# A change to a kernel

A Trainium2 kernel in raw Bass. Each change is traced through the code before it is run; then its result is given, and at the end why.

## The inputs

From the reference program:

~~~python
D_MODEL = 1024
BATCH = 1
SEQ = 256
DEPTH = 1
DEC_BATCH = 8
DEC_SEQ = 8
PAST_LEN = 2048
PAGE_SIZE = 128
D_CONF = D_MODEL
CONF_KERNEL = 31
D_SSM = D_MODEL
SSM_HEAD_DIM = 64
SSM_HEADS = D_SSM // SSM_HEAD_DIM
SSM_GROUPS = 2
SSM_HPG = SSM_HEADS // SSM_GROUPS
SSM_STATE = 128
SSM_CONV = 4
SSD_CHUNK = 128
XBC_DIM = D_SSM + 2 * SSM_GROUPS * SSM_STATE
D_MIX = D_CONF + D_SSM
IN_COLS = 2 * D_CONF + D_SSM + XBC_DIM + SSM_HEADS
MOE_GROUPS = 4
EXPERTS_PER_GROUP = 8
N_EXPERTS = MOE_GROUPS * EXPERTS_PER_GROUP
TOP_K_INNER = 2
D_EXPERT = D_MODEL // 2
EPS = 1e-6
kernel_name = 'hymba_conformer_ssd_hmoe_step'
~~~

The reference program's inputs, by name, type and shape:

~~~text
x_prompt: float32 [1, 256, 1024]
x_sample: float32 [8, 8, 1024]
state_conf_conv: float32 [1, 8, 30, 1024]
state_ssm_conv: float32 [1, 8, 3, 1536]
state_ssm: float32 [1, 8, 16, 64, 128]
ln_mix: float32 [1, 1024]
w_in: float32 [1, 1024, 4624]
conf_dw_w: float32 [1, 31, 1024]
conf_dw_b: float32 [1, 1024]
conf_ln_g: float32 [1, 1024]
conf_ln_b: float32 [1, 1024]
ssm_conv_w: float32 [1, 4, 1536]
ssm_conv_b: float32 [1, 1536]
ssm_dt_bias: float32 [1, 16]
ssm_a_log: float32 [1, 16]
ssm_d: float32 [1, 16]
ssm_norm_g: float32 [1, 1024]
w_out: float32 [1, 2048, 1024]
ln_ffn: float32 [1, 1024]
router_group_w: float32 [1, 1024, 4]
router_group_b: float32 [1, 4]
router_expert_w: float32 [1, 4, 1024, 8]
router_expert_b: float32 [1, 4, 8]
expert_w_gate: float32 [1, 32, 1024, 512]
expert_w_up: float32 [1, 32, 1024, 512]
expert_w_down: float32 [1, 32, 512, 1024]
ln_final: float32 [1024]
~~~

## The kernel

This version passes the check below. Parts that the changes do not touch are left out, as marked.

~~~python
from contextlib import ExitStack
import concourse.bass as bass
from concourse import mybir
ALU = mybir.AluOpType
ACT = mybir.ActivationFunctionType
AX = mybir.AxisListType
F32 = mybir.dt.float32
I32 = mybir.dt.int32
P = 128
D = 1024
KD = D // P
TP = 256
NB, TB = 8, 8
TS = NB * TB
T = TP + TS
TILES = [(0, 128), (128, 128), (256, 64)]
NC = D // P
KW = 31
HIST = KW - 1
SW = 4
SH = SW - 1
H, HD, NS, G = 16, 64, 128, 2
XBC = D + 2 * G * NS
XC_N = XBC // P
C_UA, C_UB, C_Z, C_X, C_DT = 0, D, 2 * D, 3 * D, 3 * D + XBC
SEQ_W = HIST + TB
U_W = HIST + TP + NB * SEQ_W
XSEQ_W = SH + TB
X_W = SH + TP + NB * XSEQ_W
# ... lines 30 to 47 left out
EXPERT = expert_units()
E_AT = {unit: j for j, unit in enumerate(EXPERT)}
R_DWB, R_LNG, R_LNB, R_NG, N_PAR = KW, KW + 1, KW + 2, KW + 3, KW + 4
def bank_jobs():
    jobs = [(("xt", r, q), "dve") for r in range(3) for q in range(2)]
    for half in range(2):
        own = range(4 * half, 4 * half + 4)
        jobs += [(("in", "b", c), "act") for c in own]
        if half == 0:
            jobs += [(("par",), "act"), (("spar",), "act")]
            jobs += [(("cst", h, q), "act") for h in range(2) for q in range(2)]
        jobs += [(("in", "a", c), "act") for c in own]
    jobs += [(("in", "dt", 0), "act")]
    for c in range(XC_N):
        jobs += [(("in", "x", c), "act")]
        if c == 0:
            jobs += [(("dtT",), "act")]
        if c == 1:
            jobs += [(("ut", q), "act") for q in range(2)] + [(("us", q), "act") for q in range(2)]
    def z(c):
        return [(("in", "z", c), "act")]
    def scan_a(r):
        own = [(("xT", r, q), "dve") for q in range(2)] + [(("bc", r), "dve"), (("ac", r), "act")]
        return own + [(("seg", r, q), "act") for q in range(4)]
# ... lines 72 to 83 stand in the diff
        jobs += [(("h0T", b, 0), "act"), (("h0T", b, 1), "dve")]
    jobs += [(("yos",), "dve"), (("yoT",), "dve")]
    for c in range(2):
        jobs += [(("sts", c, q), "dve") for q in range(2)]
    jobs += [((name,), "act") for name in ("rms4", "rms14", "rms", "rms1")]
    for c in range(2, NC):
        jobs += [(("sts", c, q), "dve") for q in range(2)]
    jobs += [(("out", 0, q), "dve") for q in range(2)] + [(("out", 1, 0), "dve")]
    jobs += [(("h2", 0, q), "dve") for q in range(2)] + [(("out", 1, 1), "dve")]
    jobs += [(("h2", 1, q), "dve") for q in range(2)] + [(("outs",), "dve")]
    jobs += [(("lg",), "dve")] + [(("h2", 2, q), "dve") for q in range(2)]
    jobs += [(("lg2",), "dve"), (("rank",), "dve"), (("first",), "dve"), (("slots",), "dve")]
    return jobs
JOBS = bank_jobs()
J = {name: n for n, (name, _) in enumerate(JOBS)}
N_CONV = J[("xT", 0, 0)]
OUT_JOBS = [("out", r, q) for r in range(2) for q in range(2)] + [("outs",)]
def bank_table():
    aside = {J[("h0T", 0, 0)]: [("yos",)], J[("sts", 0, 0)]: OUT_JOBS, J[("h2", 0, 0)]: [("lg",)]}
    until = {name: J[name] + 1 for name in (("yos",), ("lg",))}
    until.update({name: len(JOBS) for name in OUT_JOBS})
    banks, prev, last, held, own = [], [], {}, {}, {}
    b = -1
    for n, (name, _) in enumerate(JOBS):
        for wide in aside.get(n, []):
            k = 3 + OUT_JOBS.index(wide) if wide in OUT_JOBS else (b + 1) % 8
            while held.get(k, 0) > n:
                k = (k + 1) % 8
            own[wide], held[k] = k, until[wide]
            b = k
        if name in own:
            k = own[name]
        else:
            b = (b + 1) % (6 if n < N_CONV else 8)
            while held.get(b, 0) > n:
                b = (b + 1) % 8
            k = b
        banks.append(k)
        prev.append(last.get(k))
        last[k] = n
    return banks, prev
BANK, PREV = bank_table()
def moe_jobs():
    tokens = lambda i: [("tokens", (i, h), "xgt", 2 * i + h + 1) for h in range(2)]
    down = lambda i: [("down", 2 * i + j, "yo", 2 * i + j + 1) for j in range(2)]
    jobs = tokens(0)
    for i in range(NE // 2):
        jobs += [("gate", 2 * i + j, "hid", 2 * i + j + 1) for j in range(2)]
        jobs += tokens(i + 1) if i + 1 < NE // 2 else []
        jobs += down(i - 1) if i else []
        jobs += [("hidden", i, "hidt", i + 1)]
    return jobs + down(NE // 2 - 1)
# ... lines 136 to 141 left out
def build(nc, A, O):
    hn_dram = nc.dram_tensor("hn_scratch", (T, D), F32).ap()
    with ExitStack() as ctx:
# ... lines 145 to 147 left out
        def S(name):
            if name not in sems:
                sems[name] = ctx.enter_context(nc.semaphore("s_" + name))
            return sems[name]
        bank = [ctx.enter_context(nc.psum_tensor(f"bank{i}", [P, 512], F32)) for i in range(8)]
# ... lines 153 to 157 left out
        rb = sb("region_b", [P, XC_N * X_W])
        zz = sb("zz", [P, NC, T])
        xcx = sb("xcx", [P, XC_N * (T + TS)])
        vv, yt = (vy[:, NC * T * i:NC * T * i + NC * T].rearrange("p (c t) -> p c t", c=NC) for i in range(2))
        xc = xcx[:, 0:XC_N * T].rearrange("p (c t) -> p c t", c=XC_N)
        xs = xcx[:, XC_N * T:].rearrange("p (c t) -> p c t", c=XC_N)
        flat = lambda t: t[:, :, :].rearrange("p c t -> p (c t)")
        zf, vf, xcf, yf = flat(zz), vy[:, 0:NC * T], xcx[:, 0:XC_N * T], vy[:, NC * T:]
        ident = sb("ident", [P, P])
        masks = sb("masks", [P, 5 * P])
        tri, later, before, ones = (masks[:, P * i:P * i + P] for i in range(4))
# ... lines 169 to 172 left out
        spar = sb("spar", [P, XC_N, SW + 1])
# ... lines 174 to 178 left out
        ssq = sb("ssq", [P, 8])
# ... lines 180 to 187 left out
        ht = ra[:, NC * U_W:].rearrange("p (k t) -> p k t", k=KD)
        xb = rb[:, :].rearrange("p (c t) -> p c t", c=XC_N)
        xb_seq = xb[:, :, SH + TP:].rearrange("p c (b w) -> p c b w", b=NB)
        pst, sst, sstate = yf[0:N_PAR, 0:D], zf[0:SW + 1, 0:XBC], vf[0:NB * SH, 0:XBC]
# ... lines 192 to 194 left out
        usc = vv[:, :, TP:T]
        tmp = xtf[:, 0:XC_N * TS]
# ... lines 197 to 199 left out
        xtail_rows = yf[0:SH, 0:XBC]
        dtr = yf[0:H, 1600:1600 + T + TS]
        xdt = [ring[:, 0, 2 * D:3 * D], rb[:, D:2 * D]]
        xdt2 = rb[:, 2 * D:2 * D + 512]
        bm = rb[:, 2560:3072].rearrange("p (b n) -> p b n", b=NB // 2)
        bt = [xtf[:, 2816:3072], rb[:, 3072:3328]]
        bt2 = rb[:, 3584:3712]
        cbm2 = rb[:, 3712:3776]
        cbm = [xs[:, 4 * r:4 * r + 4, :].rearrange("p c t -> p (c t)").rearrange("p (g i) -> p g i", g=G)
               for r in range(2)]
        seg = [ra[:, H * P * r:H * P * r + H * P].rearrange("p (h i) -> p h i", h=H) for r in range(2)]
        seg2 = ra[:, 4096:4608].rearrange("p (h i) -> p h i", h=H // G)
        yob = ra[:, 4096:4608]
        h0t = [ra[:, D * i:D * i + D] for i in range(2)]
        smask = [ring[:, 5, H * P * r:H * P * r + H * P].rearrange("p (h i) -> p h i", h=H) for r in range(2)]
        smask2 = xtf[:, 2304:2816].rearrange("p (h i) -> p h i", h=H // G)
        xw = [ring[:, 4, D * r:D * r + D] for r in range(2)]
        xw2 = xtf[:, 2304:2816]
        cm = ring[:, 4, 2 * D:2 * D + G * 576].rearrange("p (g x) -> p g x", g=G)
        eb = ring[:, 0, 0:D].rearrange("p (c i) -> p c i", c=NC)
        hp = ring[:, 0, D:2 * D].rearrange("p (c n) -> p c n", c=NC)
        hpt = ring[:, 0, 2 * D:3 * D].rearrange("p (c n) -> p c n", c=NC)
        xcs = ring[:, 0, 3 * D + T:3 * D + T + 5 * P]
        lnr = ring[:, 0, 3 * D:3 * D + T]
        dtk2, dta2, eat, dte2 = (dt2[:, i, :] for i in range(4))
# ... lines 225 to 231 stand in the diff
        hn = vy[:, 0:3 * D].rearrange("p (r d) -> p r d", r=3)
        xgt = zf[:, 0:D].rearrange("p (k s) -> p k s", k=KD)
        xgt_more = zf[:, 0:512].rearrange("p (k s) -> p k s", k=KD)
        hidt = xcx[:, 4096:4608].rearrange("p (k s) -> p k s", k=4)
        hidt_more = xcx[:, 4096:4352].rearrange("p (k s) -> p k s", k=4)
        own_half = [slice(CAP * b, CAP * b + CAP) for b in range(2)]
        sil = [ra[own_half[b], UNIT:UNIT + 512] for b in range(2)]
        hid = [ra[own_half[b], UNIT + 512:UNIT + 1024] for b in range(2)]
        yo = zf[:, D:2 * D]
        yo_more = [zf[0:CAP, 512:1024], zf[0:CAP, 2048:2560]]
        wr = zf[:, 2048:2048 + KD * 36].rearrange("p (k n) -> p k n", k=KD)
        rbias = zf[:, 2336:2372]
        gfin, gfin_few = ra[:, 0:D], ra[:, D:D + 512]
        y_rows, y_few, junk = (vy[:, D:3 * D].rearrange("p (r d) -> p r d", r=2), vy[:, 3 * D:3 * D + 512],
                               vy[:, 3 * D + 512:4 * D])
        at = [UNIT]
        def moe(n):
            at[0] += n
            assert at[0] <= NC * U_W + KD * T
            return ra[:, at[0] - n:at[0]]
        r3 = lambda t: t.rearrange("p (r n) -> p r n", r=3)
        lg = r3(moe(3 * 36))
        ee = moe(2 * 3 * NE).rearrange("p (o u e) -> p o u e", o=2, u=3)
# ... lines 255 to 292 left out
        def bc(ap, shape):
            return ap.to_broadcast(shape)
# ... lines 295 to 302 left out
        free = {"act": S("act_read"), "dve": S("dve_read")}
        def take(pe, *name):
            n = J[name]
# ... lines 306 to 308 left out
        def got(eng, *name):
            eng.wait_ge(filled, J[name] + 1)
            return bank[BANK[J[name]]]
        def read_of(name):
            n = J[name]
            return free[JOBS[n][1]], RANK[n] + 1
        def after_read(eng, *name):
            eng.wait_ge(*read_of(name))
# ... lines 317 to 341 left out
        def _(sp_):
# ... lines 343 to 353 left out
            def slot_free(n):
                if n >= R:
                    old = UNITS[n - R]
                    if old == "o3":
                        sp_.wait_ge(filled, J[("outs",)] + 1)
                    elif old[0] == "o":
                        sp_.wait_ge(S("wo_used"), int(old[1]) + 1)
                    else:
                        sp_.wait_ge(filled, J[last[old]] + 1)
# ... lines 363 to 393 left out
            sp_.wait_ge(filled, J[("seg", 1, 3)] + 1)
# ... lines 395 to 399 left out
            sp_.wait_ge(filled, J[("yos",)] + 1)
            load_unit(n_o0 + 1)
            sp_.wait_ge(S("v_norm"), 1)
# ... lines 403 to 413 left out
            sp_.wait_ge(filled, J[("sts", NC - 1, 1)] + 1)
# ... lines 415 to 422 left out
            sp_.wait_ge(filled, J[("lg2",)] + 1)
# ... lines 424 to 471 left out
        def _(pool):
            own = [0]
            def link(ins):
                own[0] += 1
                ins.then_inc(S("pool_own"), 1)
                pool.wait_ge(S("pool_own"), own[0])
            pool.memset(rst[:, :], 1.0)
            link(pool.memset(ssq[:, :], 0.0))
            pool.memset(ssq[:, 7:8], EPS).then_inc(S("eps"), 1)
# ... lines 481 to 485 left out
            link(pool.memset(xb[:, :, 0:SH], 0.0))
# ... lines 487 to 504 left out
            w4 = lambda w, k, n: bc(w[:, 0:n, k:k + 1].unsqueeze(3), [P, n, NB, TB])
            acc = xtf[:, 512:1024].rearrange("p (c b t) -> p c b t", c=NC, b=NB)
            tmp4 = tmp[:, 0:NC * TS].rearrange("p (c b t) -> p c b t", c=NC, b=NB)
            def gate(c):
                a_, s_ = uac[c % 2], sig[c % 4]
                after_read(pool, "in", "a", c)
# ... lines 511 to 514 left out
            def tap(k):
# ... lines 516 to 522 left out
                pool.wait_ge(filled, J[("us", 1)] + 1)
                out = vv[:, :, TP:T].rearrange("p c (b t) -> p c b t", b=NB)
# ... lines 525 to 535 left out
            pool.wait_ge(filled, J[("in", "x", 3)] + 1)
            link(pool.memset(cm, 0.0))
            pool.wait_ge(S("dta"), 1)
            pool.tensor_tensor(smask2, bc(laterb[:, :].unsqueeze(1), [P, H // G, TS]),
                               bc(dta2.unsqueeze(2), [P, H // G, TS]), ALU.mult).then_inc(S("smask2"), 1)
            pool.wait_ge(filled, J[("in", "x", 7)] + 1)
            for r in range(2):
                pool.tensor_tensor(smask[r], bc(later[:, :].unsqueeze(1), [P, H, P]),
                                   bc(dta[:, r, :].unsqueeze(2), [P, H, P]), ALU.mult).then_inc(S("smask"), 1)
            after_read(pool, "in", "x", XC_N - 1)
            pool.tensor_copy(xb_seq[:, :, :, SH:], xs[:, :, :].rearrange("p c (b t) -> p c b t", b=NB))                .then_inc(S("xs_moved"), 1)
            pool.wait_ge(S("xs_moved"), 1)
            acc = xc[:, :, TP:T].rearrange("p c (b t) -> p c b t", b=NB)
            tmp4 = tmp.rearrange("p (c b t) -> p c b t", c=XC_N, b=NB)
            pool.wait_ge(S("u_out"), 16 * (1 + NB))
            link(pool.tensor_tensor(acc, xb_seq[:, :, :, 0:TB], w4(spar, 0, XC_N), ALU.mult))
            link(pool.tensor_tensor(acc, acc, w4(spar, SW, XC_N), ALU.add))
            for k in range(1, SW):
                link(pool.tensor_tensor(tmp4, xb_seq[:, :, :, k:k + TB], w4(spar, k, XC_N), ALU.mult))
# ... lines 555 to 560 left out
            for r in range(2):
                pool.wait_ge(S("dte"), r + 1)
                after_read(pool, "xT", r, 1)
                pool.tensor_tensor(xw[r].rearrange("p (h c) -> p h c", h=H),
                                   xdt[r].rearrange("p (h c) -> p h c", h=H),
                                   bc(dte[:, r, :].unsqueeze(2), [P, H, HD]), ALU.mult).then_inc(S("xw"), 1)
# ... lines 567 to 591 left out
            pool.wait_ge(filled, J[("outs",)] + 1)
# ... lines 593 to 625 left out
        def _(pe):
# ... lines 627 to 635 left out
            def project(name, unit, c):
# ... lines 637 to 641 left out
                for k in range(KD):
                    ins = pe.matmul(pt[0:m, 0:T], w[:, k, :], ht[:, k, :], start=k == 0, stop=k == KD - 1)
                ins.then_inc(filled, 1)
            def parameters_T():
# ... lines 646 to 652 left out
                for c in range(XC_N):
# ... lines 654 to 673 left out
            for c in range(XC_N):
                project(("in", "x", c), f"x{c // 4}", c % 4)
                if c == 0:
                    after_read(pe, "in", "dt", 0)
# ... lines 678 to 683 left out
                    pe.wait_ge(S("glu"), NC)
                    for q in range(2):
                        pt = take(pe, "ut", q)
                        for k in range(4):
                            ins = pe.transpose(pt[0:HIST, P * k:P * k + P], u[:, 4 * q + k, TP:TP + HIST],
                                               ident[:, :])
                        ins.then_inc(filled, 1)
                    for q in range(2):
                        pt = take(pe, "us", q)
                        for k in range(4):
                            ins = pe.transpose(pt[0:TS, P * k:P * k + P], usc[:, 4 * q + k, :], ident[:, :])
                        ins.then_inc(filled, 1)
            def chunk_sums(name, chunks):
                pt = take(pe, name)
                for i, chunk in enumerate(chunks):
                    j = 32 * (i % 4)
                    ins = pe.matmul(pt[j:j + 32, 0:T], ones[:, 0:32], chunk, start=i < 4, stop=i >= len(chunks) - 4)
                ins.then_inc(filled, 1)
            def total(name, quarters):
                after_read(pe, name + "4")
                pe.matmul(take(pe, name)[:, 0:T], ones[:, :], quarters, start=True, stop=True).then_inc(filled, 1)
            def z_tile(c):
                project(("in", "z", c), f"z{c // 4}", c % 4)
# ... lines 707 to 716 stand in the diff
                for g in range(G):
                    ins = pe.matmul(pt[:, 256 + P * g:256 + P * g + P], xc[:, NC + g, tt], xc[:, NC + G + g, tt],
                                    start=True, stop=True)
                ins.then_inc(filled, 1)
                pe.wait_ge(S("dta"), 1)
                pt = take(pe, "ac", r)
                pe.matmul(pt[:, 0:H], later[:, :], dta[:, r, :], start=True, stop=True).then_inc(filled, 1)
                pe.wait_ge(S("smask"), r + 1)
                for q in range(4):
                    pt = take(pe, "seg", r, q)
                    for k in range(4):
                        ins = pe.matmul(pt[:, P * k:P * k + P], smask[r][:, 4 * q + k, :], tri[:, :],
                                        start=True, stop=True)
                    ins.then_inc(filled, 1)
            def scan_b(r):
                pe.wait_ge(S("mdone"), r + 1)
                for q in range(2):
                    pt = take(pe, "yd", r, q)
                    for k in range(4):
                        for hh in range(2):
                            hd = 2 * (4 * q + k) + hh
                            ins = pe.matmul(pt[64 * hh:64 * hh + 64, P * k:P * k + P],
                                            xdt[r][:, HD * hd:HD * hd + HD], seg[r][:, hd, :],
# ... lines 740 to 776 left out
                    pt = take(pe, "eb2", g)
                    for k in range(8):
                        ins = pe.matmul(pt[64 * (k % 2):64 * (k % 2) + 64, NB * (k // 2):NB * (k // 2) + NB],
                                        bc(dta2[half(g), k:k + 1], [TS, HD]), bmask[half(g), :],
                                        start=True, stop=True)
                    ins.then_inc(filled, 1)
            z_tile(0)
            z_tile(1)
            after_read(pe, "in", "x", XC_N - 1)
            for q in range(3):
                pt = take(pe, "xtail", q)
                for k in range(4):
                    ins = pe.transpose(pt[0:SH, P * k:P * k + P], xb[:, 4 * q + k, TP:TP + SH], ident[:, :])
                ins.then_inc(filled, 1)
            for q in range(3):
                pt = take(pe, "xs", q)
                for k in range(4):
                    ins = pe.transpose(pt[0:TS, P * k:P * k + P], xs[:, 4 * q + k, :], ident[:, :])
                ins.then_inc(filled, 1)
            z_tile(2)
            pe.wait_ge(S("conv"), NC)
            pe.wait_ge(S("conv_s"), 1)
            chunk_sums("mean4", [vv[:, c, :] for c in range(NC)])
            z_tile(3)
# ... lines 801 to 809 stand in the diff
                for k in range(4):
                    for hh in range(2):
                        hd = 2 * (4 * q + k) + hh
# ... lines 813 to 818 stand in the diff
            after_read(pe, "st", 0, 1)
            for q in range(2):
                pt = take(pe, "hpT", q)
# ... lines 822 to 829 stand in the diff
                for k in range(4):
# ... lines 831 to 837 stand in the diff
                pt = take(pe, "yds", g)
                for k in range(8):
                    ins = pe.matmul(pt[64 * (k % 2):64 * (k % 2) + 64, TS * (k // 2):TS * (k // 2) + TS],
                                    xdt2[half(g), HD * k:HD * k + HD], seg2[half(g), k, :], start=True, stop=True)
                ins.then_inc(filled, 1)
            pe.wait_ge(S("h0_in0"), 64)
            pe.wait_ge(S("h0_in1"), 64)
            pe.wait_ge(S("cm"), 1)
            yos = take(pe, "yos")
            def states_T(b):
                for q in range(2):
                    pt = take(pe, "h0T", b, q)
                    for k in range(4):
                        ins = pe.transpose(pt[:, P * k:P * k + P], h0[4 * q + k][:, b, :], ident[:, :])
                    ins.then_inc(filled, 1)
            states_T(0)
            for b in range(NB):
                if b + 1 < NB:
                    states_T(b + 1)
                for g in range(G):
                    after_read(pe, "h0T", b, g)
                    ins = pe.matmul(yos[half(g), :], cm[:, g, TS * b:TS * b + TS], h0t[b % 2][:, 512 * g:512 * g + 512],
                                    start=b == 0, stop=b == NB - 1)
                ins.then_inc(S("yos_b") if b < NB - 1 else filled, 1)
            after_read(pe, "yos")
# ... lines 863 to 876 left out
            def out_rows(c, r, q):
                w = landed(pe, f"o{c // 4}").rearrange("p (c n) -> p c n", c=4)[:, c % 4, 512 * q:512 * q + 512]
                mix = vv[:, c, toks(r)] if c < NC else yt[:, c - NC, toks(r)]
                dst = ob[2 * r + q][:, :] if r < 2 else ob[4][64 * q:64 * q + 64, :]
                return pe.matmul(dst, mix, w, start=c == 0, stop=c == 2 * NC - 1)
            for c in range(2 * NC - 4):
# ... lines 883 to 893 left out
                if c == 2:
                    pe.wait_ge(S("ysq"), 1)
                    chunk_sums("rms4", [sq[:, k, :] for k in range(4)])
                    chunk_sums("rms14", [sq[:, 4 + k, :] for k in range(4)])
                if c == 3:
                    total("rms", rs[:, 0, :])
                    total("rms1", rs[:, 1, :])
# ... lines 901 to 915 left out
            def logits(pt, r):
                t0, n = TILES[r]
                after_read(pe, "h2", r, 1)
# ... lines 919 to 974 left out
            after_read(pe, "slots")
# ... lines 976 to 1033 left out
            yo_of = [yo[:, 512 * q:512 * q + 512] for q in range(2)]
            def combine_most(i):
                pe.wait_ge(S("places"), i + 1)
                pe.wait_ge(S("yo"), 2 * i + 2)
# ... lines 1038 to 1070 left out
            with pe.If(over > CAP):
                pe.wait_ge(S("yo"), NE)
# ... lines 1073 to 1091 left out
            pe.wait_ge(S("yo"), NE - 1)
# ... lines 1093 to 1095 left out
            pe.wait_ge(S("yo"), NE)
# ... lines 1097 to 1101 left out
        def _(act):
            act.wait_ge(S("eps"), 1)
            for r, (t0, n) in enumerate(TILES):
                act.wait_ge(S(f"x_in{r}"), 16)
                act.activation(yf[0:n, D:2 * D], xt[0:n, r, :], ACT.Square, accum_out=ssq[0:n, r:r + 1])\
                    .then_inc(S("sq"), 1)
                act.wait_ge(S("sq"), r + 1)
            act.activation(rst[:, 0:3], ssq[:, 0:3], ACT.Sqrt, scale=1.0 / D, bias=ssq[:, 7:8]).then_inc(S("rt"), 1)
# ... lines 1110 to 1127 left out
            for c in range(XC_N):
                ins = act.activation(xb_seq[:, c, :, 0:SH],
# ... lines 1130 to 1157 left out
            for c in range(XC_N):
                pt = got(act, "in", "x", c)
                act.activation(xb[:, c, SH:SH + TP], pt[:, 0:TP], ACT.Copy)
# ... lines 1161 to 1166 left out
                if c == 3:
# ... lines 1168 to 1170 left out
                    act.activation(sp[:, 1, :], sp[:, 0, :], ACT.Exp, scale=-1.0).then_inc(S("dt_exp"), 1)
                if c == 1:
# ... lines 1173 to 1176 left out
                    after_read(act, "us", 1)
# ... lines 1178 to 1181 left out
            def z_tile(c, func):
                act.activation(zz[:, c, :], got(act, "in", "z", c)[:, 0:T], func).then_inc(free["act"], 1)
            c4 = lambda t: t[:, :].rearrange("p (c i) -> p c i", c=4)
            def scan_a(r):
                act.activation(dte[:, r, :], got(act, "ac", r)[:, 0:H], ACT.Exp).then_inc(free["act"], 1)
                after_read(act, "ac", r)
                act.sem_inc(S("dte"), 1)
                for q in range(4):
                    act.activation(seg[r][:, 4 * q:4 * q + 4, :], c4(got(act, "seg", r, q)), ACT.Exp)\
                        .then_inc(free["act"], 1)
            def quarters(name, dst):
                act.activation(dst, got(act, name)[:, 0:T], ACT.Copy, scale=1.0 / 32).then_inc(free["act"], 1)
            z_tile(0, ACT.Silu)
            z_tile(1, ACT.Silu)
            for q in range(3):
                rows_out(xtail_rows, got(act, "xtail", q), q)
            act.wait_ge(S("conv_s"), 1)
            for q in range(3):
                rows_out(xs_rows, got(act, "xs", q), q)
            after_read(act, "xs", 2)
            act.dma_start(O["new_ssm_conv_prompt"][0, 0], xtail_rows).then_inc(S("x_out"), 16)
            for t in range(SH):
                act.dma_start(O["new_ssm_conv_sample"][0, :, t, :], xs_rows[TB - SH + t:TS:TB, :])\
                    .then_inc(S("x_out"), 16)
            z_tile(2, ACT.Silu)
            quarters("mean4", lnr)
            act.wait_ge(S("xconv_s"), 1)
            act.activation(xcs[:, 0:4 * P].rearrange("p (k g t) -> p k g t", k=4, g=G),
                           xc[:, 0:NC, TP:T].rearrange("p (g k) t -> p k g t", g=G), ACT.Silu)
            act.activation(xcs[:, 4 * P:5 * P].rearrange("p (g t) -> p g t", g=G), xc[:, NC:NC + G, TP:T], ACT.Silu)\
# ... lines 1212 to 1231 stand in the diff
            for q in range(2):
                act.activation(hp[:, 4 * q:4 * q + 4, :], c4(got(act, "st", 0, q)), ACT.Copy).then_inc(free["act"], 1)
            pt = got(act, "ac2")
            act.activation(eat, pt[:, 0:8], ACT.Exp)
            act.activation(dte2, pt[:, 8:16], ACT.Exp).then_inc(free["act"], 1)
            act.activation(seg2, got(act, "seg2")[:, :].rearrange("p (h i) -> p h i", h=8), ACT.Exp)\
                .then_inc(free["act"], 1)
            for g in range(G):
# ... lines 1240 to 1252 stand in the diff
            for b in range(NB):
                pt = got(act, "h0T", b, 0)
                if b >= 2:
                    act.wait_ge(S("yos_b"), b - 1)
                act.activation(h0t[b % 2][:, 0:512], pt[:, :], ACT.Copy).then_inc(free["act"], 1)
                c = b
                ins = act.activation(vv[:, c, :], vv[:, c, :], ACT.Silu, scale=par[:, c, R_LNG:R_LNG + 1],
                                     bias=par[:, c, R_LNB:R_LNB + 1])
            ins.then_inc(S("v_done"), 1)
            act.wait_ge(S("gated"), 1)
            act.activation(sq, yt[:, :, :], ACT.Square).then_inc(S("ysq"), 1)
            quarters("rms4", rs[:, 0, :])
            quarters("rms14", rs[:, 1, :])
            for g, name in enumerate(("rms", "rms1")):
                pt = got(act, name)
                act.activation(rs[:, g, :], pt[:, 0:T], ACT.Sqrt, scale=1.0 / (D // G), bias=ssq[:, 7:8])\
                    .then_inc(free["act"], 1)
            def square2(r):
                n = TILES[r][1]
                act.wait_ge(S("x2"), r + 1)
                act.activation(zf[0:n, 0:D], xt[0:n, r, :], ACT.Square, accum_out=ssq[0:n, r:r + 1])\
                    .then_inc(S("sq2"), 1)
                act.wait_ge(S("sq2"), r + 1)
                act.activation(rst[:, r:r + 1], ssq[:, r:r + 1], ACT.Sqrt, scale=1.0 / D, bias=ssq[:, 7:8])\
                    .then_inc(S("rt2"), 1)
            def normed(r):
                n = TILES[r][1]
                act.wait_ge(S("rinv"), r + 1)
                act.activation(hn[0:n, r, :], xt[0:n, r, :], ACT.Copy, scale=rst[0:n, 3 + r:4 + r])\
# ... lines 1282 to 1291 left out
            def silu(e):
# ... lines 1293 to 1295 left out
                act.activation(sil[b], job_bank("gate", e)[0:CAP, :], ACT.Silu).then_inc(S("sil"), 1)
            def rows_back(e):
                act.wait_ge(S("dn_done"), e + 1)
                pt = job_bank("down", e)
                for q in range(2):
                    ins = act.activation(yo[own_half[e % 2], 512 * q:512 * q + 512],
                                         pt[CAP * q:CAP * q + CAP, :], ACT.Copy)
                ins.then_inc(S("yo"), 1)
# ... lines 1304 to 1314 left out
            with act.If(over > CAP):
                with act.Fori(0, MAXPASS - 1) as q:
                    with act.Fori(0, NE) as e:
                        n = q * NE + e
                        act.wait_ge(S("sl_gu"), n + 1)
                        act.activation(sil[0], b_gu[0:CAP, :], ACT.Silu).then_inc(S("sl_sil"), 1)
# ... lines 1321 to 1323 left out
            act.activation(ssq[:, 6:7], ssq[:, 7:8], ACT.Sqrt)
            def square3(m, i, to):
                act.wait_ge(S("summed"), i + 1)
                act.activation(junk, acc[m][:, :], ACT.Square, accum_out=to).then_inc(S("sq3"), 1)
                act.wait_ge(S("sq3"), i + 1)
            def part(to, of, rows):
                act.activation(to, of, ACT.Identity, scale=1.0 / D, bias=ssq[rows, 7:8]).then_inc(S("part3"), 1)
            def root(to, of, rest, n):
                act.wait_ge(S("part3"), n)
                act.activation(to, of, ACT.Sqrt, scale=1.0 / D, bias=rest).then_inc(S("rt3"), 1)
            square3(0, 0, ssq[:, 0:1])
            part(rst[:, 7:8], ssq[:, 0:1], slice(0, P))
            square3(2, 1, ssq[:, 1:2])
            part(ssq[:, 5:6], ssq[:, 1:2], slice(0, P))
            square3(1, 2, ssq[:, 3:4])
            root(rst[:, 0:1], ssq[:, 3:4], rst[:, 7:8], 1)
            square3(3, 3, ssq[:, 4:5])
            root(rst[:, 1:2], ssq[:, 4:5], ssq[:, 5:6], 2)
            square3(4, 4, ssq[:, 2:3])
            part(rst[0:TS, 6:7], ssq[TS:P, 2:3], slice(TS, P))
            part(rst[TS:P, 6:7], ssq[0:TS, 2:3], slice(0, TS))
            root(rst[:, 2:3], ssq[:, 2:3], rst[:, 6:7], 4)
# ... lines 1346 to 1351 left out
        def _(dve):
            own = [0]
            def link(ins):
                own[0] += 1
                ins.then_inc(S("dve_own"), 1)
                dve.wait_ge(S("dve_own"), own[0])
# ... lines 1358 to 1361 left out
            link(dve.reciprocal(rst[:, 3:6], rst[:, 0:3]))
# ... lines 1363 to 1366 left out
            for r, (t0, n) in enumerate(TILES):
                for q in range(2):
                    pt = got(dve, "xt", r, q)
                    v = pt[:, :].rearrange("p (k t) -> p k t", k=4)[:, :, 0:n]
                    tt_(ht[:, 4 * q:4 * q + 4, toks(r)], v,
                        bc(lnmix[:, 4 * q:4 * q + 4].unsqueeze(2), [P, 4, n]), ALU.mult).then_inc(free["dve"], 1)
# ... lines 1373 to 1395 left out
            def softplus(c0):
                if c0 == 4:
                    after_read(dve, "dtT")
                    dve.wait_ge(S("ssm_in"), 16 * 5)
                    dve.wait_ge(S("consts"), 1)
                    link(tt_(dtk[:, :, :], dtk[:, :, :], bc(dtb[:, :].unsqueeze(1), [P, 3, H]), ALU.add))
# ... lines 1402 to 1407 left out
                link(dve.reciprocal(poly, sp[:, 2, :]))
# ... lines 1409 to 1416 left out
                link(stt(dta[:, :, :], dtk[:, :, :], -1.0, bc(alog[:, :].unsqueeze(1), [P, 3, H]),
# ... lines 1418 to 1423 left out
            after_read(dve, "par")
            conv(u, vv, par, R_DWB, KW, NC, lambda c: dve.wait_ge(S("glu"), c + 1), S("conv"), S("tap"), softplus)
            dve.wait_ge(S("u_out"), 16 * (1 + NB))
            dve.wait_ge(S("conv"), NC)
            conv(xb, xc, spar, SW, SW, XC_N, lambda c: after_read(dve, "in", "x", c), S("xconv"), S("xtap"))
            pt = got(dve, "mean")
            stt(vv[:, :, :], bc(pt[:, 0:T].unsqueeze(1), [P, NC, T]), -1.0 / D, vv[:, :, :], ALU.mult, ALU.add)\
                .then_inc(free["dve"], 1)
            after_read(dve, "mean")
            dve.sem_inc(S("v_mean"), 1)
            c4 = lambda t: t[:, :].rearrange("p (c i) -> p c i", c=4)
            def scan_in(r):
                for q in range(2):
                    pt = got(dve, "xT", r, q)
                    tt_(xdt[r][:, 512 * q:512 * q + 512].rearrange("p (h c) -> p h c", h=8),
                        pt[:, :].rearrange("p (h c) -> p h c", h=8),
                        bc(dtk[:, r, 8 * q:8 * q + 8].unsqueeze(2), [P, 8, HD]), ALU.mult).then_inc(free["dve"], 1)
                pt = got(dve, "bc", r)
                dve.tensor_copy(bt[r], pt[:, 0:G * NS])
                tt_(cbm[r], pt[:, 256:512].rearrange("p (g i) -> p g i", g=G),
                    bc(tri[:, :].unsqueeze(1), [P, G, P]), ALU.mult).then_inc(free["dve"], 1)
            def scan_mul(r):
                after_read(dve, "bc", r)
                for q in range(4):
                    after_read(dve, "seg", r, q)
                    v = seg[r][:, 4 * q:4 * q + 4, :]
                    ins = tt_(v, v, bc(cbm[r][:, q // 2:q // 2 + 1, :], [P, 4, P]), ALU.mult)
                ins.then_inc(S("mdone"), 1)
            dve.wait_ge(S("xs_moved"), 1)
            scan_in(0)
            scan_mul(0)
# ... lines 1455 to 1460 stand in the diff
            pt = got(dve, "bc2")
            dve.tensor_copy(bt2, pt[:, 0:P])
            tt_(cbm2, pt[:, P:P + TS], trib[:, :], ALU.mult).then_inc(free["dve"], 1)
            after_read(dve, "bc2")
            after_read(dve, "seg2")
            tt_(seg2, seg2, bc(cbm2.unsqueeze(1), [P, 8, TS]), ALU.mult).then_inc(S("mdone"), 1)
            after_read(dve, "ac2")
# ... lines 1468 to 1476 stand in the diff
                    .then_inc(free["dve"], 1)
            after_read(dve, "yo", 1)
            for q in range(2):
                v = yt[:, 4 * q:4 * q + 4, toks(1)]
                tt_(v, v, c4(got(dve, "yd", 1, q)), ALU.add).then_inc(free["dve"], 1)
            for q in range(2):
                pt = got(dve, "st", 1, q)
                for k in range(4):
                    c = 4 * q + k
                    ins = stt(hp[:, c, :], hp[:, c, :], eb[:, c, P - 1:P], pt[:, P * k:P * k + P], ALU.mult, ALU.add)
                ins.then_inc(free["dve"], 1)
            after_read(dve, "st", 1, 1)
            dve.sem_inc(S("hp_done"), 1)
            for g in range(G):
                dve.tensor_copy(yt[:, 4 * g:4 * g + 4, TP:T],
                                got(dve, "yds", g)[:, 0:256].rearrange("p (c i) -> p c i", c=4))\
                    .then_inc(free["dve"], 1)
            for b in range(NB):
                pt = got(dve, "h0T", b, 1)
                if b >= 2:
                    dve.wait_ge(S("yos_b"), b - 1)
                dve.tensor_copy(h0t[b % 2][:, 512:1024], pt[:, :]).then_inc(free["dve"], 1)
            pt = got(dve, "yos")
            tt_(h8(yob), h8(pt[:, :]), bc(eat.unsqueeze(2), [P, 8, HD]), ALU.mult).then_inc(free["dve"], 1)
            after_read(dve, "yds", 1)
            pt = got(dve, "yoT")
            v = yt[:, :, TP:T].rearrange("p (g k) t -> p g k t", g=G)
            tt_(v, v, pt[:, :].rearrange("p (k g t) -> p g k t", k=4, g=G), ALU.add).then_inc(free["dve"], 1)
            after_read(dve, "yoT")
            def state_update(c):
# ... lines 1507 to 1513 left out
                after_read(dve, "sts", c, 1)
                dve.sem_inc(S("h0_new"), 1)
            for c in range(NC):
                ins = stt(yt[:, c, :], xc[:, c, :], dsk[:, c:c + 1], yt[:, c, :], ALU.mult, ALU.add)
            link(ins)
            dve.wait_ge(S("z_done"), 1)
            tt_(yt[:, :, :], yt[:, :, :], zz[:, :, :], ALU.mult).then_inc(S("gated"), 1)
            after_read(dve, "eb2", 1)
            for c in range(2):
                state_update(c)
            for g, name in enumerate(("rms", "rms1")):
                after_read(dve, name)
                link(dve.reciprocal(rs[:, g, :], rs[:, g, :]))
                for k in range(4):
                    c = 4 * g + k
                    ins = stt(yt[:, c, :], yt[:, c, :], par[:, c, R_NG:R_NG + 1], rs[:, g, :], ALU.mult, ALU.mult)
# ... lines 1530 to 1533 left out
            def out_add(r, halves):
# ... lines 1535 to 1538 left out
                if q == 1:
                    after_read(dve, "out", r, 1)
                    dve.sem_inc(S("x2"), 1)
            def out_add_few():
# ... lines 1543 to 1547 left out
                after_read(dve, "outs")
                dve.sem_inc(S("x2"), 1)
            def h2_gain(r):
                n = TILES[r][1]
                for q in range(2):
                    pt = got(dve, "h2", r, q)
                    v = pt[:, :].rearrange("p (k t) -> p k t", k=4)[:, :, 0:n]
                    tt_(h2t[:, 4 * q:4 * q + 4, toks(r)], v,
                        bc(lnffn[:, 4 * q:4 * q + 4].unsqueeze(2), [P, 4, n]), ALU.mult).then_inc(free["dve"], 1)
            def inverse(r):
                dve.wait_ge(S("rt2"), r + 1)
                dve.reciprocal(rst[:, 3 + r:4 + r], rst[:, r:r + 1]).then_inc(S("rinv"), 1)
            def biased(name, tiles):
# ... lines 1561 to 1567 left out
                after_read(dve, name)
# ... lines 1569 to 1584 left out
            def wide(n, w):
                return bc(cols[:, n, :].unsqueeze(2), [P, 3, w])
            def first_max(vals, w, mx, out, desc, tmp_):
                link(dve.tensor_reduce(col(mx), vals, AX.X, ALU.max))
                link(tt_(tmp_, vals, wide(mx, w), ALU.is_equal))
                link(tt_(tmp_, tmp_, bc(desc.unsqueeze(1), [P, 3, w]), ALU.mult))
# ... lines 1591 to 1596 left out
            of_group = bc(og.unsqueeze(3), [P, 3, NG, EG])
# ... lines 1598 to 1603 left out
            in_group = lambda t: bc(t.unsqueeze(2), [P, 3, NG, EG])
# ... lines 1605 to 1609 left out
            tt_(val[:, :, :, 0, :], ee, bc(tokid.unsqueeze(1).unsqueeze(3), [P, 2, 3, NE]), ALU.mult)
            dve.wait_ge(S("g_exp"), 1)
            link(dve.tensor_reduce(col(M_G1), sg4, AX.X, ALU.add))
            link(dve.reciprocal(col(M_G1), col(M_G1)))
            dve.wait_ge(S("e_exp"), 1)
            link(dve.tensor_scalar(col(M_R), col(M_E), 1.0, None, ALU.add))
            link(dve.reciprocal(col(M_R), col(M_R)))
            link(tt_(col(M_W1), col(M_G1), col(M_R), ALU.mult))
            link(tt_(col(M_W2), col(M_W1), col(M_E), ALU.mult))
            tt_(val[:, :, :, 1, :], ee, bc(cols[:, M_W1:M_W2 + 1, :].unsqueeze(3), [P, 2, 3, NE]), ALU.mult)
# ... lines 1620 to 1624 left out
            tt_(first.rearrange("p u (j s) -> p u j s", j=2), bc(slotno.unsqueeze(1).unsqueeze(1), [P, 3, 2, CAP]),
                bc(first_at.unsqueeze(3), [P, 3, 2, CAP]), ALU.is_equal).then_inc(S("first"), 1)
            dve.tensor_copy(cnt, pt[:, 3 * NE:4 * NE])
            tt_(tee, ee, bc(r3(pt[:, 0:3 * NE]).unsqueeze(1), [P, 2, 3, NE]), ALU.mult).then_inc(free["dve"], 1)
            pt = got(dve, "first")
            dve.tensor_scalar(gpair[:, 0:1], pt[:, 0:1], BIG, None, ALU.add).then_inc(S("idx"), 1)
            after_read(dve, "rank")
            link(dve.tensor_reduce(places_of, tee, AX.X, ALU.add))
            def slot_select():
                return tt_(osel.rearrange("p o u s -> p (o u) s"), bc(slotno.unsqueeze(1), [P, 6, CAP]),
                           bc(places_of.rearrange("p n r -> p (n r)").unsqueeze(2), [P, 6, CAP]), ALU.is_equal)
# ... lines 1636 to 1638 left out
            after_read(dve, "first")
# ... lines 1640 to 1659 left out
            def tokens(i, h):
                dve.wait_ge(S("xg_T"), 2 * i + h + 1)
                src = job_bank("tokens", (i, h))
                tt_(xgt[:, 4 * h:4 * h + 4, :], src[:, :].rearrange("p (k s) -> p k s", k=4),
                    bc(lnffn[:, 4 * h:4 * h + 4].unsqueeze(2), [P, 4, P]), ALU.mult).then_inc(S("xgt"), 1)
            def tokens_more():
                return tt_(xgt_more, b_t[:, :].rearrange("p (k s) -> p k s", k=KD),
                           bc(lnffn[:, :].unsqueeze(2), [P, KD, CAP]), ALU.mult)
# ... lines 1668 to 1682 left out
            def half_back(pt, q):
                for h in range(2):
                    ins = dve.tensor_copy(yo[own_half[1], 512 * q + 256 * h:512 * q + 256 * h + 256],
# ... lines 1686 to 1690 left out
            for q in range(2):
                ins = dve.tensor_copy(yo[own_half[0], 512 * q:512 * q + 512], pt[CAP * q:CAP * q + CAP, :])
            ins.then_inc(S("yo"), 1)
# ... lines 1694 to 1696 left out
            half_back(job_bank("hidden", NE // 2 - 1), 1).then_inc(S("yo"), 1)
# ... lines 1698 to 1720 left out
            def inverse3(i, r):
                dve.wait_ge(S("rt3"), i + 1)
                link(dve.reciprocal(rst[:, 3 + r:4 + r], rst[:, r:r + 1]))
# ... lines 1724 to 1736 left out
_OUTS = [("y_prompt", (1, TP, D)), ("y_sample", (NB, TB, D)), ("new_conf_conv_prompt", (1, 1, HIST, D)),
         ("new_ssm_conv_prompt", (1, 1, SH, XBC)), ("new_ssm_prompt", (1, 1, H, HD, NS)),
         ("new_conf_conv_sample", (1, NB, HIST, D)), ("new_ssm_conv_sample", (1, NB, SH, XBC)),
# ... lines 1740 to 1745 left out
    arrays, ins, outs = {}, {}, {}
# ... lines 1747 to 1749 left out
        ins[name] = nc.dram_tensor(f"in_{name}", a.shape, mybir.dt.from_np(a.dtype), kind="ExternalInput").ap()
# ... lines 1751 to 1755 left out
~~~

## The check

Each version is built for the chip and then run in the instruction-level simulator with its race detector on. The run must end, and the outputs must be finite and agree with the reference within bounds. A version can fail by a data race, a semaphore race, a deadlock, NaN or inf, wrong values, a read of memory that it has not written, or a refusal by the build. The simulator fills memory that was never written with NaN and refuses most reads of bytes that still belong to an earlier tile.

## Change 1, to the kernel above

~~~diff
--- before.py
+++ after.py
@@ -72,12 +72,12 @@
     jobs += z(0) + z(1)
     jobs += [(("xtail", q), "act") for q in range(3)] + [(("xs", q), "act") for q in range(3)]
     jobs += z(2) + [(("mean4",), "act")] + z(3) + [(("mean",), "dve")] + z(4) + z(5)
-    jobs += scan_a(0) + z(6) + scan_a(1) + [(("eb", q), "act") for q in range(2)] + z(7)
+    jobs += scan_a(0) + z(6) + [(("var4",), "act")] + scan_a(1) + [(("eb", q), "act") for q in range(2)]
+    jobs += [(("var",), "act")] + z(7)
     jobs += [((kind, 0, q), "act") for kind in ("yd", "st") for q in range(2)]
     jobs += [(("xT2",), "dve"), (("bc2",), "dve"), (("ac2",), "act"), (("seg2",), "act")]
     jobs += [(("eb2", g), "act") for g in range(G)]
-    jobs += [(("hpT", q), "act") for q in range(2)] + [(("var4",), "act")] + [(("yo", q), "dve") for q in range(2)]
-    jobs += [(("var",), "act")]
+    jobs += [(("hpT", q), "act") for q in range(2)] + [(("yo", q), "dve") for q in range(2)]
     jobs += [((kind, 1, q), "dve") for kind in ("yd", "st") for q in range(2)]
     jobs += [(("yds", g), "dve") for g in range(G)]
     for b in range(NB):
@@ -225,7 +225,7 @@
         ebd = sp[:, 0:2, :].rearrange("p a b -> p (a b)")[:, 0:TS].rearrange("p (c b) -> p c b", c=NC)
         h0 = [ring[:, (N_MIX + c // 4) % R, D * (c % 4):D * (c % 4) + D].rearrange("p (b n) -> p b n", b=NB)
               for c in range(NC)]
-        vsq = ht
+        vsq = yt
         rs = ra[:, 0:2 * T].rearrange("p (g t) -> p g t", g=G)
         sq = rb[:, 0:NC * T].rearrange("p (c t) -> p c t", c=NC)
         h2t = ra[:, 0:KD * T].rearrange("p (k t) -> p k t", k=KD)
@@ -707,10 +707,12 @@
             def scan_a(r):
                 tt = toks(r)
                 for q in range(2):
+                    pe.wait_ge(S("xact"), q + 1)
                     pt = take(pe, "xT", r, q)
                     for k in range(4):
                         ins = pe.transpose(pt[:, P * k:P * k + P], xc[:, 4 * q + k, tt], ident[:, :])
                     ins.then_inc(filled, 1)
+                pe.wait_ge(S("xact"), 3)
                 pt = take(pe, "bc", r)
                 for g in range(G):
                     pe.transpose(pt[:, P * g:P * g + P], xc[:, NC + g, tt], ident[:, :])
@@ -801,9 +803,10 @@
             total("mean", lnr)
             z_tile(4)
             z_tile(5)
-            pe.wait_ge(S("xact"), 1)
             scan_a(0)
             z_tile(6)
+            pe.wait_ge(S("vsq"), 1)
+            chunk_sums("var4", [vsq[:, c, :] for c in range(NC)])
             scan_a(1)
             for q in range(2):
                 pt = take(pe, "eb", q)
@@ -813,6 +816,7 @@
                         ins = pe.matmul(pt[64 * hh:64 * hh + 64, P * k:P * k + P],
                                         bc(dta[:, 1, hd:hd + 1], [P, HD]), tri[:, :], start=True, stop=True)
                 ins.then_inc(filled, 1)
+            total("var", lnr)
             z_tile(7)
             scan_b(0)
             scan_sample()
@@ -822,8 +826,6 @@
                 for k in range(4):
                     ins = pe.transpose(pt[:, P * k:P * k + P], hp[:, 4 * q + k, :], ident[:, :])
                 ins.then_inc(filled, 1)
-            pe.wait_ge(S("vsq"), 1)
-            chunk_sums("var4", [vsq[:, c, :] for c in range(NC)])
             after_read(pe, "hpT", 1)
             for q in range(2):
                 pt = take(pe, "yo", q)
@@ -831,7 +833,6 @@
                     ins = pe.matmul(pt[:, P * k:P * k + P], hpt[:, 4 * q + k, :], xc[:, NC + G + q, toks(1)],
                                     start=True, stop=True)
                 ins.then_inc(filled, 1)
-            total("var", lnr)
             scan_b(1)
             pe.wait_ge(S("mdone"), 3)
             for g in range(G):
@@ -1212,20 +1213,23 @@
                 .then_inc(S("xcs"), 1)
             act.wait_ge(S("xcs"), 1)
             act.activation(xc[:, :, TP:T], xc[:, :, TP:T], ACT.Silu).then_inc(S("xact_s"), 1)
-            for c in range(3, 6):
-                z_tile(c, ACT.Silu)
-            act.wait_ge(S("xconv"), XC_N)
             for q in range(3):
+                z_tile(3 + q, ACT.Silu)
+                act.wait_ge(S("xconv"), 4 * q + 4)
                 v = xc[:, 4 * q:4 * q + 4, 0:TP]
-                ins = act.activation(v, v, ACT.Silu)
-            ins.then_inc(S("xact"), 1)
+                act.activation(v, v, ACT.Silu).then_inc(S("xact"), 1)
             scan_a(0)
+            act.wait_ge(S("x_out"), 16 * (1 + SH))
+            act.wait_ge(S("v_mean"), 1)
+            act.activation(vsq, vv[:, :, :], ACT.Square).then_inc(S("vsq"), 1)
             z_tile(6, ACT.Copy)
+            quarters("var4", lnr)
             scan_a(1)
             for q in range(2):
                 act.activation(eb[:, 4 * q:4 * q + 4, :], c4(got(act, "eb", q)), ACT.Exp).then_inc(free["act"], 1)
+            act.activation(lnr, got(act, "var")[:, 0:T], ACT.Sqrt, scale=1.0 / D, bias=ssq[:, 7:8])\
+                .then_inc(free["act"], 1)
             z_tile(7, ACT.Copy)
-            act.wait_ge(S("x_out"), 16 * (1 + SH))
             for q in range(2):
                 act.activation(yt[:, 4 * q:4 * q + 4, toks(0)], c4(got(act, "yd", 0, q)), ACT.Copy)\
                     .then_inc(free["act"], 1)
@@ -1240,13 +1244,8 @@
                 act.activation(ebd[:, 4 * g:4 * g + 4, :],
                                got(act, "eb2", g)[:, 0:32].rearrange("p (c b) -> p c b", c=4), ACT.Exp)\
                     .then_inc(free["act"], 1)
-            act.wait_ge(S("v_mean"), 1)
-            act.activation(vsq, vv[:, :, :], ACT.Square).then_inc(S("vsq"), 1)
             for q in range(2):
                 act.activation(hpt[:, 4 * q:4 * q + 4, :], c4(got(act, "hpT", q)), ACT.Copy).then_inc(free["act"], 1)
-            quarters("var4", lnr)
-            act.activation(lnr, got(act, "var")[:, 0:T], ACT.Sqrt, scale=1.0 / D, bias=ssq[:, 7:8])\
-                .then_inc(free["act"], 1)
             after_read(act, "in", "z", 7)
             act.activation(zz[:, 6:8, :], zz[:, 6:8, :], ACT.Silu).then_inc(S("z_done"), 1)
             act.wait_ge(S("v_norm"), 1)
@@ -1455,6 +1454,9 @@
             dve.wait_ge(S("xconv_s"), 1)
             scan_in(1)
             scan_mul(1)
+            after_read(dve, "var")
+            link(dve.reciprocal(lnr, lnr))
+            tt_(vv[:, :, :], vv[:, :, :], bc(lnr.unsqueeze(1), [P, NC, T]), ALU.mult).then_inc(S("v_norm"), 1)
             h8 = lambda t: t.rearrange("p (h c) -> p h c", h=8)
             pt = got(dve, "xT2")
             tt_(h8(xdt2), h8(pt[:, :]), bc(dtk2.unsqueeze(2), [P, 8, HD]), ALU.mult).then_inc(free["dve"], 1)
@@ -1468,9 +1470,6 @@
             tt_(h8(xw2), h8(xdt2), bc(dte2.unsqueeze(2), [P, 8, HD]), ALU.mult).then_inc(S("xw2"), 1)
             tt_(bm, bc(bt2.unsqueeze(1), [P, NB // 2, NS]), bc(bmask4[:, :].unsqueeze(2), [P, NB // 2, NS]), ALU.mult)\
                 .then_inc(S("bm"), 1)
-            after_read(dve, "var")
-            link(dve.reciprocal(lnr, lnr))
-            tt_(vv[:, :, :], vv[:, :, :], bc(lnr.unsqueeze(1), [P, NC, T]), ALU.mult).then_inc(S("v_norm"), 1)
             after_read(dve, "eb", 1)
             for q in range(2):
                 tt_(yt[:, 4 * q:4 * q + 4, toks(1)], c4(got(dve, "yo", q)), eb[:, 4 * q:4 * q + 4, :], ALU.mult)\
~~~

### Trace

1. Hunks in order.
- `bank_jobs`: `var4` moves after `z(6)`, `var` after the `eb` jobs. J, BANK, PREV and RANK are recomputed; the job count is unchanged.
- `vsq` changes from `ht` (tail of `ra`) to `yt` (second half of `vy`), [P, 8, 320] in both cases.
- PE `scan_a`: waits on `xact` at 1 and 2 before the `xT` transposes and 3 before `bc`.
- PE main: the `xact` 1 wait goes; the `vsq` wait and `var4` sums follow `z_tile(6)`; `total("var", lnr)` follows `eb`. The old places are deleted.
- Act: z 3, 4, 5 alternate with in-place Silu on `xc` groups, `xact` now counting three. The `x_out` wait, `v_mean` wait and Square follow `scan_a(0)`; `quarters("var4")` follows z 6; the Sqrt of `var` follows `eb`.
- DVE: reciprocal of `lnr` and normalisation of `vv` move from after `bm` to after `scan_mul(1)`.

2. Does PE issue order equal JOBS order? `filled` waits use `J[name] + 1`. PE issues scan_a(0): xT 0, xT 1, bc, ac, seg 0 to 3; then z 6, var4, scan_a(1), eb 0, eb 1, var, z 7, yd/st 0, the sample jobs, hpT, yo, yd/st 1. The new list has that order throughout. The counts agree.

3. Do reader ranks agree? Act releases ac 0, seg 0 0 to 3, z 6, var4, ac 1, seg 1 0 to 3, eb 0, eb 1, var, z 7, yd 0, and so on. The act-tagged jobs come in that order. Earlier it releases z 2, mean4, z 3, z 4, z 5; `mean` belongs to DVE. DVE releases mean, xT/bc 0, xT/bc 1, xT2, bc2; its moved block releases no bank. Each `after_read` therefore names the right increment.

4. Does the shifted bank table break a hold? The jobs moved lie between z 6 and yd 1, and none is set aside. Job counts ahead of `h0T`, `sts` and `h2` are unchanged, so the round-robin value there is unchanged. Inside the stretch each bank's previous job comes from `prev`. The body of `take` is left out, but it is the one path every job uses. A matmul into a bank still being read would be a bank collision; this stays governed by PREV.

5. Are the split `xact` waits strong enough? Act does, for q = 0, 1, 2: `act.wait_ge(S("xconv"), 4 * q + 4)`, then Silu on `xc[:, 4q:4q+4, 0:256]`, incrementing `xact`.
- PE q = 0 reads channels 0 to 3 after `xact` 1.
- PE q = 1 reads channels 4 to 7 after `xact` 2.
- `bc` reads `NC + g` and `NC + G + g`, channels 8 to 11, after `xact` 3.

For r = 1 the waits are already met. The Trainium skill's PSUM page calls the ScalarE queue strict FIFO, and all increments come from that one engine, each attached to its activation.

6. Does `xconv` 4 mean that channels 0 to 3 are finished? The body of `conv` is left out. The printed hints are `S("xconv")` reaching XC_N = 12, the per-channel callback `lambda c: after_read(dve, "in", "x", c)`, and `if c0 == 4:` in `softplus`, which names a group starting at 4. One increment per channel gives 4, 8, 12. Nothing printed contradicts it, but the point rests on unseen lines. DVE writing later groups of `xc` does not touch an earlier group's columns.

7. Does any other engine wait on `xact` for the old meaning of 1? In the printed lines only PE waits on it. Pool and DVE use `xact_s`, `xconv_s` or bank reads, where shown. Some pool lines are left out, so nothing is concluded about them.

8. Is `yt` free when Square writes it? Its earlier aliases in the printed lines are `pst`, `dtr` (`yf[0:H, 1600:...]`), `xtail_rows` (`yf[0:SH, 0:XBC]`) and the early x-square scratch.
- `xtail_rows` leaves by DMA with `x_out`. Four DMAs of 16 give 64, and `act.wait_ge(S("x_out"), 16 * (1 + SH))` waits for 64, now directly before Square. The full count is the landing point.
- `dtr` feeds `dtT`; DVE waits `after_read(dve, "dtT")` in `softplus`, before `v_mean`, so that transpose is over.
- Conformer output rows, if placed there, are covered by DVE's `u_out` wait, which precedes `v_mean`.
- The earliest other printed writer after that is act's own `yd` 0 copy.

This closes on the moved `x_out` wait.

9. Is `vsq` overwritten before PE has read it? Act writes `yt` prompt columns after `got(act, "yd", 0, q)`. `filled` at yd 0 comes after var4 on PE, and matmuls complete in program order. DVE writes toks(1) after `got(dve, "yo", q)` and columns 256 to 319 after `got(dve, "yds", g)`, both later in `filled`. All are ordered. PE reads `vsq` only after `vsq` >= 1, so all 320 columns of the eight chunks are written.

10. Is `vv` right for Square? DVE's mean subtraction covers the whole of `vv`, and `v_mean` rises after its completion. DVE's next write of `vv` is the normalisation, behind `after_read(dve, "var")`. The chain is Square, `vsq`, PE var4, act quarters, PE var, act Sqrt, DVE. There is no overlap, and the moved block still precedes act's `v_norm` wait and its `vv` Silu.

11. `lnr` has three writes by act: mean quarters, var4 quarters, Sqrt. The second follows `got(act, "var4")`, after PE's mean total has read it. PE var waits `after_read(pe, name + "4")`. The Sqrt follows `got(act, "var")`, after that matmul. DVE's reciprocal is linked before the multiply. In ring slot 0, `lnr` is 3D to 3D+320; `eb`, `hp`, `xdt[0]` and `xcs` lie outside it.

12. SP waits `yos` and then `v_norm` before further loads. Does an earlier `v_norm` open slot 0 too soon? `yos` needs DVE's `h0T` reads, which follow the `eb` and `hp` reads of st 1 on DVE. The last `lnr` read is still covered by `v_norm`. Closed; the output DMA waits for `hp` are not printed.

13. Can a cycle form?
- Act, after z 3, waits `xconv` 4; DVE's conv needs only x-bank reads already done.
- DVE next needs `mean`; PE makes it from mean4, which act read before z 3.
- Act's scan_a(0) needs PE, which needs `xact` 3 (already raised) and `smask` 1 from pool.
- Act's Square needs `v_mean`, raised by DVE before `scan_in(0)`, and its own queued DMAs.
- PE, having filled z 6, waits `vsq`; Square precedes act's read of z 6 and needs nothing later from PE.

For bank reuse, var4 and scan_a(1) displace roughly xT and bc of r = 0, which DVE reads after `v_mean`. DVE reaches the `var` wait only after scan_in(1) and scan_mul(1), so xT/bc of r = 1 are released before PE needs their banks for eb and var. Then act reads eb and var without DVE. Pool's `xs_moved` and `xconv_s` do not depend on the moved block. SP's `seg` 1 3 wait becomes later, but none of the printed producers of `vsq` needs a load behind it. No cycle.

14. Operands: Square reads SBUF and writes fp32 SBUF. `chunk_sums` keeps 32-row output tiles with N = 320, under 512. Nothing grows in space.

15. Weighing: no printed line gives a fault. The riskiest new access is the early Square into `yt`, closed by the `x_out` 64 and `v_mean` waits before it and by `filled` order after it. The remaining doubt is the increment pattern inside `conv` and unseen users of `yf` or `xact`. The forecast is a pass.

Verdict before the run: it passes the check (chance of passing: 87 in 100).

### Result

The version failed with a data race.

~~~text
PsumBankConflict: PSUM bank conflict (core 0): PE WRITE(bank6) and the earlier DVE READ(bank6) both use PSUM bank 6, partitions 0-31, and nothing orders them: the earlier instruction is DVE instruction #327 and engine PE is only synchronized with DVE instructions through #296.
Prior Instruction I-4852 : DVE TensorScalarPtr wait:S[s_xtap]>=35 out=[dt.float32@xcx_set+3200:[[4608, 128], [1, 256]]] in=[dt.float32@region_b_set+3473:[[4164, 128], [1, 256]], dt.float32@spar_set+53:[[60, 128], [1, 1]], dt.float32@bank6_set:[[512, 128], [1, 256]]] op0=AluOpType.mult reverse0=False op1=AluOpType.add reverse1=False apply_transpose=False is_tensor_scalar_addr=False is_scalar_tensor_tensor=True is_tensor_tensor_scan=False negate_second_output=False  update:S[s_xconv]++1
Current Instruction I-1273 :  PE Matmult wait:S[s_xact]>=1 out=[dt.float32@bank6_set:[[512, 128], [1, 128]]] in=[dt.float32@ident_set:[[128, 128], [1, 128]], dt.float32@xcx_set:[[4608, 128], [1, 128]]] start_tensor_calc=True stop_tensor_calc=True is_transpose=True tile_size=(128, 128) tile_position=(0, 0) 
~~~

## Trying a fix

The earlier party, DVE #327, reads bank6 and writes xcx+3200, channel 10 (3200/320), raising `xconv`: the convolution likely accumulates in banks 6 and 7. `bank_table` keeps jobs before `N_CONV`, ("xT", 0, 0), in banks 0 to 5. Sixty jobs precede it, so xT 0 0 and 0 1 get banks 6 and 7, with no earlier job in PREV. PE's transpose waits only `xact` 1, hence `xconv` 4, synchronising it through DVE #296; formerly `xact` 1 followed all twelve. The split wait in `scan_a` set the race off. A repair can keep both early xT jobs off banks 6 and 7. Moving `N_CONV` to ("bc", 0), which follows `xact` 3, does so and mends xT 0 1 too; an `xconv` 12 wait before xT would undo the split.

~~~diff
--- before.py
+++ after.py
@@ -97,5 +97,5 @@
 JOBS = bank_jobs()
 J = {name: n for n, (name, _) in enumerate(JOBS)}
-N_CONV = J[("xT", 0, 0)]
+N_CONV = J[("bc", 0)]
 OUT_JOBS = [("out", r, q) for r in range(2) for q in range(2)] + [("outs",)]
 def bank_table():
~~~

The xT 0 jobs take banks 0 and 1 after act's reads of z 2 and mean4; bc starts at bank 2. Banks 6 and 7 first serve seg 0 2 and 0 3, behind `xact` 3 and so `xconv` 12. Later jobs rotate by two with the same reuse distances, and the table returns to its old phase at `sts`, where the output banks leave b at 7. No new wait closes a cycle. Left-out uses of `N_CONV` or a hidden second fault remain the risk. Chance of passing: 88 in 100.

The patched version passed the check.

The run bears out the bank clash; use of bank 7 is a reading of left-out `conv` lines. The patch cures the fault and keeps the split waits, though no chip ran it. The forecast's "same reuse distances" does not hold throughout: bc, ac, seg 0 0 and seg 0 1 now reuse banks after six jobs, not eight, and the first three `sts` jobs and the five output jobs also follow other jobs in their banks than before the patch. The patch gives up a little freedom: by `PREV`, ac now waits for DVE's read of `mean`, formerly seg 0 1's wait.

## Why change 1 failed

A wait may order a bank's handover that no job table records. `PREV` knows only jobs, and the modulus in `b = (b + 1) % (6 if n < N_CONV else 8)` withholds two banks from them until `N_CONV`. Before the change, act's Silu waited for all `XC_N` channels, which released those banks as well as `xc`.

The race is real on a chip: the Trainium skill's PSUM page says a TensorE write meeting a VectorE access in one bank and quadrant raises `PSUM_COLLISION` and can give wrong data. The transpose could also overwrite what conv still has to read.

The trace in hindsight. Step 4 went wrong. It said a collision "stays governed by PREV" because `take` "is the one path every job uses". It assumed that only jobs use the banks, and never asked why the modulus is 6 before `N_CONV`. That printed line shows two banks withheld from the jobs and suggests that they are withheld until conv ends.

Step 5 then tested the weakened `xact` waits only against the `xc` data they hand over. The old wait's second duty, releasing the conv banks, appears in no step. Step 15 consequently said that no printed line gives a fault, and named the Square into `yt` as the riskiest access. The reading of `xconv` in step 6 fits the message's `s_xconv` increment and is not the fault. The patched version leaves the Square and the split waits as they were, and passes.

To carry over. When one completion wait is split into partial waits, list every resource the full wait released, PSUM scratch banks used outside the job table included. Find the first job that the bank allocator puts in such a bank, and check that the partial waits ahead of that job still cover the bank's last use.
